# A change to a kernel

A Trainium2 kernel in raw Bass. Each change is traced through the code before it is run; then its result is given, and at the end why.

## The inputs

From the reference program:

~~~python
D_MODEL = 1024
BATCH = 1
SEQ = 256
DEPTH = 1
D_MIX = D_MODEL
CONV_CH = D_MIX // 2
CONV_WIDTH = 31
FOX_HEADS = 8
FOX_HEAD_DIM = 64
FOX_WIDTH = FOX_HEADS * FOX_HEAD_DIM
Q_BLOCK = 128
N_MEM = 256
MEM_HEADS = 4
MEM_HEAD_DIM = 128
MEM_INNER = MEM_HEADS * MEM_HEAD_DIM
D_FF = 4 * D_MODEL
EPS = 1e-6
NEG_INF = -1e30
IN_COLS = 2 * CONV_CH + 3 * FOX_WIDTH + FOX_HEADS
N_META = 16
D_MIX_2 = 2 * D_MODEL
SSD_HEAD_DIM = 64
SSD_HEADS = 24
D_SSD = SSD_HEADS * SSD_HEAD_DIM
SSD_GROUPS = 4
SSD_STATE = 128
SSD_CONV = 4
SSD_CHUNK = 128
D_XBC = D_SSD + 2 * SSD_GROUPS * SSD_STATE
D_SC = D_MIX_2 - D_SSD
SC_CONV = 3
D_IN = D_SSD + D_XBC + SSD_HEADS + 3 * D_SC
PEER_HEADS = 8
PEER_KEYS = 128
PEER_EXPERTS = PEER_KEYS * PEER_KEYS
PEER_TOPK = 16
PEER_QDIM = 256
PEER_HALF = PEER_QDIM // 2
PEER_BLOCK = 512
_drawn_inputs = setup_inputs
def setup_inputs(seed=0):
    out = dict(first_inputs(seed))
    for name, value in second_inputs(seed + 1).items():
        if name != "x":
            out[name + "_2"] = value
    return out
def setup_inputs(seed=0):
    import zlib
    import numpy as np
    out = dict(_drawn_inputs(seed))
    spreads = {}
    factors = {'conv_ln_b': 3.039, 'conv_ssd_b_2': 4.47, 'd_skip_2': 4.028, 'g_ffn_2': 3.04}
    for name, (base, spread) in spreads.items():
        noise = np.random.default_rng([zlib.crc32(name.encode()), seed]).standard_normal(out[name].shape)
        drawn = base * np.exp(spread * noise) if base else spread * noise
        out[name] = __import__('jax').numpy.asarray(drawn.astype(out[name].dtype))
    for name, factor in factors.items():
        out[name] = (out[name] * factor).astype(out[name].dtype)
    return out
~~~

## The kernel

This version passes the check below. Parts that the changes do not touch are left out, as marked.

~~~python
from contextlib import ExitStack
import numpy as np
import concourse.bass as bass
from concourse import mybir
P = 128
F32 = mybir.dt.float32
F32R = mybir.dt.float32r
U32 = mybir.dt.uint32
BF16 = mybir.dt.bfloat16
ACT = mybir.ActivationFunctionType
ALU = mybir.AluOpType
AX_X = mybir.AxisListType.X
D = 1024
KT = D // P
T = 256
# ... lines 16 to 21 stand in the diff
CT = CONV_CH // P
FOX_H, FOX_D = 8, 64
MEM_H, MEM_D = 4, 128
FF_CHUNKS = 4 * D // P
META = 16
SSD_H, SSD_D, SSD_G = 24, 64, 4
HG = SSD_H // SSD_G
GW = HG * SSD_D
D_SSD = SSD_H * SSD_D
# ... lines 31 to 57 left out
for _name, _n in (("conv_w", CT * CONV_W), ("conv_b", CT), ("ln_g", CT), ("ln_b", CT), ("ssd_w", XBC_T * 4),
                  ("ssd_b", XBC_T), ("sc_w", SC_T * 3), ("w_f", KT * FOX_H), ("w_dt", KT * SSD_H)):
# ... lines 60 to 63 left out
for _name, _n in (("b_forget", FOX_H), ("dt_bias", SSD_H), ("a_log", SSD_H), ("d_skip", SSD_H),
# ... lines 65 to 81 left out
        self.eng, self.sem, self.n = eng, sem, 0
# ... lines 83 to 88 left out
def build(nc, stream, gain_cols, cols, rows, post_gains, x, mem, meta, keys_in, out, h2_spill):
    ctx = ExitStack()
    with ctx:
        def sb(name, shape, dt=F32):
            return ctx.enter_context(nc.sbuf_tensor(name, shape, dt))
        def ps(name, shape):
            return ctx.enter_context(nc.psum_tensor(name, shape, F32))
        def sem(name):
            return ctx.enter_context(nc.semaphore(name))
        raw = sb("raw", [P, SLOTS, BLK])
        wh = sb("wh", [P, SLOTS, BLK], F32R)
        wl = sb("wl", [P, SLOTS, BLK], F32R)
        x_at = (nc.sbuf_base + 31) // 32 * 32
        X = sb("X", [P, TT, D])
# ... lines 103 to 113 stand in the diff
        stat = sb("stat", [P, 48])
        choice_at = (nc.sbuf_base + 31) // 32 * 32
        picks = sb("picks", [P, 3, T])
        numbers = sb("numbers", [P, KEYS])
        arena_at = (nc.sbuf_base + 31) // 32 * 32
        arena = sb("arena", [P, 32 * BLK])
        def at(name, shape, offset, dt=F32, base=None):
            return nc.alloc_sbuf_tensor_at(name, shape, dt, offset=(arena_at if base is None else base) + offset)
# ... lines 122 to 128 stand in the diff
        V = at("V", [P, TT, 512], 46656)
        UP = at("UP", [P, CT, CONV_W - 1 + T], 50752)
        CV = at("CV", [P, CT, T], 55328)
        SQ = at("SQ", [P, CT, T], 59424)
        xn = at("xn", [P, 3, D], 63520)
        mh = at("mh", [P, KT, T], 79904, F32R)
# ... lines 135 to 141 stand in the diff
        mixl = at("mixl", [P, 8, T], 30272, F32R)
        moh = at("moh", [P, 4, T], 38464, F32R)
        mol = at("mol", [P, 4, T], 42560, F32R)
# ... lines 145 to 159 left out
        XDT = at("XDT", [P, TT, D_SSD], 40576)
        XDD = at("XDD", [P, D_SSD], 56960)
        XDM = at("XDM", [META, D_SSD], 63104)
# ... lines 163 to 169 stand in the diff
        exs = at("exs", [P, 120], 77568)
        QP = at("QP", [P, 16, T], 8768)
        hid = at("hid", [P, AHEAD, T], 0)
# ... lines 173 to 190 left out
        peer_ah = at("peer_ah", [P, 2, T], 0, F32R, base=x_at)
        peer_al = at("peer_al", [P, 2, T], 2048, F32R, base=x_at)
# ... lines 193 to 197 left out
        AO = ps("AO", [P, 2, 512])
        M = ps("M", [P, 2, 512])
        THIN = KT * (FOX_H + SSD_H)
        thin_h = at("thin_h", [P, THIN], 0, F32R, base=choice_at)
        thin_l = at("thin_l", [P, THIN], 4 * THIN, F32R, base=choice_at)
        thin_t = at("thin_t", [SSD_H, TM], 8 * THIN, base=choice_at)
# ... lines 204 to 210 left out
        consts = sem("consts")
# ... lines 212 to 215 left out
        norm_turned, norm_hi, norm_lo = sem("norm_turned"), sem("norm_hi"), sem("norm_lo")
# ... lines 217 to 222 left out
        f_z, f_ln, logf, dec_done = sem("f_z"), sem("f_ln"), sem("logf"), sem("dec_done")
# ... lines 224 to 229 left out
        hid_prod, hid_hi, hid_lo = sem("hid_prod"), sem("hid_hi"), sem("hid_lo")
        xconv, xsilu, z_out = sem("xconv"), sem("xsilu"), sem("z_out")
        dt_prod, dt_z, dt_ln, dt_a = sem("dt_prod"), sem("dt_z"), sem("dt_ln"), sem("dt_a")
# ... lines 233 to 238 stand in the diff
            "au_done", "seg_prod", "seg_exp", "seg_m", "y_prod"))
        off_prod, off_done = sem("off_prod"), sem("off_done")
        y_add, y_skip, y_gate = sem("y_add"), sem("y_skip"), sem("y_gate")
# ... lines 242 to 261 left out
        def sc_bank(n):
            return AO[:, 1, :] if n % 2 == 0 else Y[:, 1, 512:1024]
# ... lines 264 to 288 left out
        def turn_bank(n, i, k):
# ... lines 290 to 292 left out
            return [AO[:, e, :], AO[:, 1 - e, :], M[:, 0, :], M[:, 1, :], Y[:, 0, 0:512], Y[:, 0, 512:],
                    Y[:, 1, 0:512], Y[:, 1, 512:]][i][:, 0:P]
        groups = [("first", 0, 0), ("second", 0, 0), ("second", 0, 1),
                  ("first", 1, 0), ("second", 1, 0), ("second", 1, 1)]
        FOX_GROUPS = len(groups)
        groups += [("mem", h, 0) for h in range(MEM_H)]
        def members(g):
            kind, n, m = groups[g]
            if kind == "first":
                return [(n + 2 * i, 0, P) for i in range(4)]
            if kind == "second":
                return [(n + 4 * m + 2 * i, 1, 2 * P) for i in range(2)]
            return [(n, j, 2 * P) for j in range(TT)]
        def peaks(g, first, i=None):
            o = first + 4 * (g % 2)
            return stat[:, o:o + len(members(g))] if i is None else stat[:, o + i:o + i + 1]
        def turned_bank(g):
            return Y[:, 0, 0:512] if g < FOX_GROUPS else AO[:, 0, :]
        def value_bank(g):
            return Y[:, 0, 512:] if g < FOX_GROUPS else AO[:, 1, :]
        def outputs(g):
            kind, n, m = groups[g]
            b = value_bank(g)
            if kind == "mem":
                return b[:, 0:T], moh[:, n, :], mol[:, n, :]
            r = slice(FOX_D * n, FOX_D * n + FOX_D)
            k = slice(CT, CT + 4) if kind == "first" else slice(CT + 2 * m, CT + 2 * m + 2)
            c = slice(0, P) if kind == "first" else slice(P, 2 * P)
# ... lines 321 to 323 left out
        def _(sp):
# ... lines 325 to 342 left out
            def fetch(groups, first, place):
                with sp.Fori(*groups) as i:
                    for s in range(SLOTS):
                        sp.wait_ge(split_lo, i * SLOTS + (first + s - 3))
# ... lines 347 to 365 left out
        def _(act):
# ... lines 367 to 378 left out
            def mem_scale():
                for k, (src, r, c) in enumerate(pieces()):
                    nc.scalar.activation(xn[0:r, k, :], src, ACT.Square,
                                         accum_out=stat[0:r, k:k + 1]).then_inc(norm_ss, 1)
                for k, (src, r, c) in enumerate(pieces()):
# ... lines 384 to 386 left out
            def mem_part(k, q):
                _, r, c = pieces()[k]
                g = 2 * k + q
                act.wait_ge(norm_turned, g + 1)
# ... lines 391 to 411 left out
            def evac(name, j, dest, n=T, scale=1.0, i=0, func=ACT.Copy):
                e = A_BASE[name] + j
                act.wait_ge(w_used, i * 4 + (STREAM[name] + j + 1))
                if func is ACT.Copy and type(scale) is float and scale == 1.0:
                    nc.scalar.copy(dest, AO[:, e % 2, 0:n]).then_inc(a_free, 1)
                else:
                    nc.scalar.activation(dest, AO[:, e % 2, 0:n], func, scale=scale).then_inc(a_free, 1)
# ... lines 419 to 438 left out
            for j in range(8):
                evac("qk", j, QK[:, j, :], scale=-FOX_D ** -0.5 if j < 4 else 1.0)
                split(STREAM["qk"] + 4, j)
                if j == 0:
                    thin_copy(0, FOX_H, T)
# ... lines 444 to 453 left out
            def exponents(g):
# ... lines 455 to 457 left out
                for i, (_, _, n) in enumerate(members(g)):
# ... lines 459 to 470 left out
            for s in range(8):
                if s < FOX_GROUPS:
                    exponents(s)
                if s < 4:
                    evac("mk", s, MK[:, s, :])
                if s == 7:
# ... lines 477 to 483 stand in the diff
                if 2 <= s < 7:
                    values_high(s - 2)
# ... lines 486 to 492 left out
            for c in range(CT + 1):
                if c < CT:
                    nc.scalar.activation(SQ[:, c, :], CV[:, c, :], ACT.Silu,
                                         bias=colp[:, COL["ln_b"] + c:COL["ln_b"] + c + 1],
                                         scale=colp[:, COL["ln_g"] + c:COL["ln_g"] + c + 1]).then_inc(ln_silu, 1)
                if c:
                    act.wait_ge(ln_silu, c)
                    nc.scalar.copy(mixh[:, c - 1, :], SQ[:, c - 1, :]).then_inc(ln_hi, 1)
# ... lines 501 to 541 left out
            def mlp(name, n, hid, act_, ah, func, base):
                b0 = STREAM[name]
                def hidden(s, i):
                    b = b0 if type(i) is int and i + s == 0 else b0 + 2 * s - 1
                    act.wait_ge(w_used, i * 4 + (b + 1))
                    nc.scalar.activation(hid[:, s, :], AO[:, s, 0:T], func).then_inc(a_free, 1)
                def high(s, i):
                    act.wait_ge(hid_prod, i * 2 + (base + s + 1))
# ... lines 550 to 575 left out
            for j in range(4):
                evac("xbc", j, XB[:, j, 3:], TM)
                split(STREAM["xbc"] + 4, j)
                if j == 1:
                    thin_copy(1, SSD_H, TM)
            act.wait_ge(dt_z, 2)
            step(nc.scalar.activation(dtz[0:META, 1, 0:24], dtz[0:META, 1, 0:24], ACT.Exp))
            step(nc.scalar.activation(dtz[:, 1, 24:72], dtz[:, 1, 24:72], ACT.Exp))
            step(nc.scalar.activation(rowp[:, ROW["a_log"]:ROW["a_log"] + SSD_H],
                                      rowp[:, ROW["a_log"]:ROW["a_log"] + SSD_H], ACT.Exp))
            step.wait()
            nc.scalar.activation(dtz[0:META, 1, 0:24], dtz[0:META, 1, 0:24], ACT.Ln, bias=1.0).then_inc(dt_ln, 1)
            nc.scalar.activation(dtz[:, 1, 24:72], dtz[:, 1, 24:72], ACT.Ln, bias=1.0).then_inc(dt_ln, 1)
# ... lines 589 to 625 left out
            def decays(k):
                act.wait_ge(seg_prod, k + 1)
# ... lines 628 to 678 left out
            def hidden(c, b, s, i=0):
                act.wait_ge(w_used, i * 4 + (b + 1))
                nc.scalar.activation(hid[:, c, :], AO[:, s % 2, 0:T], ACT.Gelu).then_inc(a_free, 1)
# ... lines 682 to 727 left out
            def both(c, s, i, first):
# ... lines 729 to 733 left out
                nc.scalar.activation(hid[:, c, :], AO[:, s, 0:T], ACT.Gelu).then_inc(a_free, 1)
# ... lines 735 to 771 left out
        def _(dve):
# ... lines 773 to 782 left out
            def mem_part(k, q):
# ... lines 784 to 786 left out
                for i in range(4):
                    kt = 4 * q + i
                    ins = nc.vector.scalar_tensor_tensor(
                        out=ml[:, kt, c:c + r], in0=M[:, g % 2, P * i:P * i + r],
                        scalar=gain[:, KT + kt:KT + kt + 1],
                        in1=mh[:, kt, c:c + r].bitcast(F32), op0=ALU.mult, op1=ALU.subtract)
# ... lines 793 to 798 left out
            def tile_low(n, k, first=0, last=KT):
                _, r, c = tile(n, k)
                for i in range(first, last):
                    dve.wait_ge(tile_hi, KT * (TILE_BASE[n] + TILES[n].index(k)) + (KT if k == 2 else i + 1))
                    nc.vector.scalar_tensor_tensor(
                        out=xl[:, i, c:c + r], in0=turn_bank(n, i, k)[:, 0:r],
                        scalar=gain[:, n * KT + i:n * KT + i + 1],
                        in1=xh[:, i, c:c + r].bitcast(F32), op0=ALU.mult, op1=ALU.subtract).then_inc(tile_lo, 1)
# ... lines 807 to 828 left out
            nc.vector.tensor_tensor(thin_l[:, :], colp[:, COL["w_f"]:COL["w_f"] + THIN], thin_h[:, :].bitcast(F32),
                                    ALU.subtract).then_inc(thin_lo, 1)
# ... lines 831 to 834 left out
            tap_at = {t: k for k, t in enumerate(taps)}
# ... lines 836 to 867 left out
            def forget(part):
                z8 = stat[:, 32:48].rearrange("p (j h) -> p j h", j=TT)
                zf = SQ[:, 0, 0:16].rearrange("p (j h) -> p j h", j=TT)
                if part == 0:
                    dve.wait_ge(f_prod, 1)
                    dve.wait_ge(row_in, 16)
                    bf = rowp[:, ROW["b_forget"]:ROW["b_forget"] + FOX_H]
                    step(nc.vector.tensor_tensor(zf, M[:, 0, 0:16].rearrange("p (j h) -> p j h", j=TT),
                                                 bf[:, None, :].to_broadcast([P, TT, FOX_H]), ALU.add))
                    step.wait()
                    nc.vector.scalar_tensor_tensor(out=z8, in0=zf, scalar=-1.0, in1=zf, op0=ALU.mult, op1=ALU.min)\
                        .then_inc(f_z, 1)
                    nc.vector.tensor_scalar(zf, zf, 0.0, None, ALU.min).then_inc(f_z, 1)
# ... lines 881 to 886 stand in the diff
                if j == 1:
                    forget(0)
                if 2 <= j < 6:
# ... lines 890 to 902 left out
            def probabilities(g):
# ... lines 904 to 908 left out
                nc.vector.tensor_tensor(p, p, peaks(g, 32)[:, :, None].to_broadcast([P, n, 512 // n]), ALU.mult)\
                    .then_inc(at_p, 1)
            def values_low(g):
                dve.wait_ge(at_hi, g + 1)
                src, dh, dl = outputs(g)
                nc.vector.tensor_tensor(dl, src, dh.bitcast(F32), ALU.subtract).then_inc(at_lo, 1)
# ... lines 915 to 931 left out
            nc.vector.scalar_tensor_tensor(out=CV[:, :, :], in0=AO[:, 0, 0:T][:, None, :].to_broadcast([P, CT, T]),
# ... lines 933 to 938 left out
            nc.vector.tensor_scalar(v, AO[:, 1, 0:T], 1.0 / CONV_CH, EPS, ALU.mult, ALU.add).then_inc(ln_var, 1)
# ... lines 940 to 942 left out
            nc.vector.tensor_tensor(CV[:, :, :], CV[:, :, :], v[:, None, :].to_broadcast([P, CT, T]), ALU.mult)\
                .then_inc(ln_y, 1)
            split(STREAM["wout"] + 4, 1)
            for c in range(CT):
                dve.wait_ge(ln_hi, c + 1)
                nc.vector.tensor_tensor(mixl[:, c, :], SQ[:, c, :], mixh[:, c, :].bitcast(F32), ALU.subtract)\
# ... lines 949 to 990 left out
            def mlp(name, n, hid, act_, ah, al, func, free_base, base):
# ... lines 992 to 995 left out
                def low(s, i):
                    dve.wait_ge(hid_hi, i * 2 + (base + s + 1))
                    nc.vector.tensor_tensor(al[:, s, :], act_[:, s, :], ah[:, s, :].bitcast(F32), ALU.subtract)\
# ... lines 999 to 1028 left out
            db = rowp[:, ROW["dt_bias"]:ROW["dt_bias"] + SSD_H]
            ea = rowp[:, ROW["a_log"]:ROW["a_log"] + SSD_H]
            parts = ((META, 0, 1), (P, 24, 2))
            for r, o, n in parts:
                step(nc.vector.tensor_tensor(dtz[0:r, 0, o:o + 24 * n].rearrange("p (j h) -> p j h", j=n),
                                             M[0:r, 0, o:o + 24 * n].rearrange("p (j h) -> p j h", j=n),
                                             db[0:r, None, :].to_broadcast([r, n, SSD_H]), ALU.add))
            step.wait()
            for r, o, n in parts:
                z = dtz[0:r, 0, o:o + 24 * n]
                nc.vector.scalar_tensor_tensor(out=dtz[0:r, 1, o:o + 24 * n], in0=z, scalar=-1.0, in1=z,
                                               op0=ALU.mult, op1=ALU.min).then_inc(dt_z, 1)
            dve.wait_ge(dt_ln, 2)
            for r, o, n in parts:
                step(nc.vector.scalar_tensor_tensor(out=dtz[0:r, 2, o:o + 24 * n], in0=dtz[0:r, 0, o:o + 24 * n],
                                                    scalar=0.0, in1=dtz[0:r, 1, o:o + 24 * n],
                                                    op0=ALU.max, op1=ALU.add))
            step.wait()
            for r, o, n in parts:
                nc.vector.scalar_tensor_tensor(
                    out=dtz[0:r, 3, o:o + 24 * n].rearrange("p (j h) -> p j h", j=n),
# ... lines 1050 to 1055 stand in the diff
                        src = XB[:, i * 4 + j, w:w + TM]
                        dst = XS[:, i * 4 + j, :]
                        o = COL["ssd_w"]
# ... lines 1059 to 1066 left out
            def xbc_groups(first, last):
                with dve.Fori(first, last) as i:
                    if first:
# ... lines 1070 to 1076 left out
            nc.vector.tensor_tensor(exs[0:META, 96:120], exs[0:META, 96:120], dtz[0:META, 2, 0:24], ALU.mult)\
                .then_inc(xdd_w, 1)
            nc.vector.tensor_tensor(exs[:, 48:72], exs[:, 48:72], dtz[:, 2, 24:48], ALU.mult).then_inc(xdd_w, 1)
# ... lines 1080 to 1085 left out
            def per_head(col0, g, n=HG, w=SSD_D):
                return exs[:, col0 + HG * g:col0 + HG * g + n][:, :, None].to_broadcast([P, n, w])
# ... lines 1088 to 1119 left out
            def sc_low(k):
                dve.wait_ge(sc_hi, k + 1)
                nc.vector.tensor_tensor(m2l[:, XS_T + k, :], SCX[:, SC_T + k, 0:T],
                                        m2h[:, XS_T + k, :].bitcast(F32), ALU.subtract).then_inc(sc_lo, 1)
# ... lines 1124 to 1131 left out
            def masked(c):
                dve.wait_ge(cb_prod, c + 1)
                nc.vector.tensor_tensor(CBM[:, :, :], M[:, 0, :].rearrange("p (g l) -> p g l", g=SSD_G),
                                        upper[:, None, :].to_broadcast([P, SSD_G, P]), ALU.mult).then_inc(cb_mask, 1)
# ... lines 1136 to 1140 left out
            def part(p):
                return slice(PART_COLS * p, PART_COLS * p + PART_COLS)
            def add_diagonal(c, p):
# ... lines 1144 to 1146 left out
                nc.vector.tensor_tensor(YO[c][:, part(p)], YO[c][:, part(p)], yd[:, part(p)], ALU.add)\
                    .then_inc(y_add, 1)
            def add_skip(c, p):
                dve.wait_ge(y_add, 3 * c + p + 1)
                dve.wait_ge(xd_done, c + 1)
                nc.vector.tensor_tensor(YO[c][:, part(p)], YO[c][:, part(p)], XT[:, c + 1, part(p)], ALU.add)\
# ... lines 1153 to 1219 left out
            for j in range(14):
# ... lines 1221 to 1223 left out
                for k in range(6):
                    if TURN_AT[k] == j:
                        c, q = divmod(k, 3)
                        dve.wait_ge(y_hi, k + 1)
                        nc.vector.tensor_tensor(m2l[:, 4 * q:4 * q + 4, P * c:P * c + P],
                                                M[:, k % 2, :].rearrange("p (k t) -> p k t", k=4),
                                                m2h[:, 4 * q:4 * q + 4, P * c:P * c + P].bitcast(F32),
                                                ALU.subtract).then_inc(y_lo, 1)
# ... lines 1232 to 1246 left out
            for j in range(17):
                hs = j - 1
                if hs >= 0:
                    dve.wait_ge(s_out, hs + 1)
                    for vals, top, pos in lists(hs):
                        first = step(nc.vector.max(top[:, 0:8], vals))
                if hs >= 1:
                    find_second(hs - 1, seen)
                if hs >= 0:
                    step.wait(first)
# ... lines 1257 to 1314 left out
            for j in range(TT):
                step.wait()
                for half in range(2):
                    turn(nc.vector.tensor_tensor(eqs[:, half, :, :],
                                                 PF[:, half, j, :][:, :, None].to_broadcast([P, HK, TOPK]),
                                                 ranks[:, half, :][:, None, :].to_broadcast([P, HK, TOPK]),
                                                 ALU.is_equal), 1.1)
                step.wait()
                for half in range(2):
                    e = eqs[:, half, :, :].rearrange("p (h k) a -> p h k a", h=PEER_H)
                    turn(nc.vector.tensor_tensor(
                        e, e, IB[:, j, :, half, :][:, :, None, :].to_broadcast([P, PEER_H, TOPK, TOPK]), ALU.mult), 1.1)
# ... lines 1327 to 1337 left out
            for j in range(TT):
                nc.vector.tensor_tensor(NAT[:, j, 2, :].rearrange("p (h k) -> p h k", h=PEER_H), BV[:, j, :, :],
                                        gsum[:, 1, PEER_H * j:PEER_H * j + PEER_H][:, :, None]
                                        .to_broadcast([P, PEER_H, TOPK]), ALU.mult).then_inc(top_nat, 1)
# ... lines 1342 to 1346 left out
            def one_hots(c):
# ... lines 1348 to 1350 left out
                nc.vector.tensor_tensor(hots[:, s, 0, :, :], numbers[:, None, :].to_broadcast([P, BATCH, KEYS]),
                                        picks[:, 1, c * BATCH:c * BATCH + BATCH][:, :, None]
                                        .to_broadcast([P, BATCH, KEYS]), ALU.is_equal).then_inc(hot2, 1)
# ... lines 1354 to 1369 left out
            def low_part(n, s, slot):
                dve.wait_ge(hid_hi, n + (FF_CHUNKS + 1))
                nc.vector.tensor_tensor(peer_al[:, s, :], hid[:, slot, :], peer_ah[:, s, :].bitcast(F32),
                                        ALU.subtract).then_inc(hid_lo, 1)
            def both(c, s, i, w, first):
                weigh(c, w, c + (-WIN * w))
                low_part(c, s, c)
                if not first:
# ... lines 1378 to 1412 left out
                dve.wait_ge(fin_rstd, j + 1)
                nc.vector.scalar_tensor_tensor(out=fin_x[:, j, :], in0=fin_t[:, j, :], scalar=stat[:, 12 + j:13 + j],
                                               in1=fin_g[:, :], op0=ALU.mult, op1=ALU.mult).then_inc(fin_y, 1)
# ... lines 1416 to 1436 stand in the diff
                nc.gpsimd.tensor_tensor(dst, dst, neg_half[0:dst.shape[0], :].to_broadcast(list(dst.shape)), ALU.pow)\
                    .then_inc(done, 1)
            def tile_root(n, k):
# ... lines 1440 to 1448 left out
                    inverse_root(stat[:, 12 + j:13 + j], stat[:, 4 + j:5 + j], D, post_rstd)
            norm(0)
            for k in range(TT):
# ... lines 1452 to 1462 stand in the diff
                if p == 0:
                    tile_root(4, 2)
            def bc(t, r, w=SSD_D):
                return t[:, :, None].to_broadcast([r, SSD_H, w])
            def spread_xdd(c):
                r, o, dst = (META, 96, XDM) if c == 0 else (P, 48, XDD)
                nc.gpsimd.tensor_tensor(dst[0:r, :].rearrange("p (h d) -> p h d", h=SSD_H),
                                        XT[0:r, c, :].rearrange("p (h d) -> p h d", h=SSD_H),
                                        bc(exs[0:r, o:o + 24], r), ALU.mult).then_inc(xdd_done, 1)
            def decay_inputs(k):
# ... lines 1473 to 1481 stand in the diff
                                        bc(dtz[:, 2, 24 * (c + 1):24 * (c + 2)], P), ALU.mult).then_inc(xdt_done, 1)
            def skip(c):
                nc.gpsimd.tensor_tensor(XT[:, c + 1, :].rearrange("p (h d) -> p h d", h=SSD_H),
                                        XT[:, c + 1, :].rearrange("p (h d) -> p h d", h=SSD_H),
                                        bc(rowp[:, ROW["d_skip"]:ROW["d_skip"] + SSD_H], P), ALU.mult)\
                    .then_inc(xd_done, 1)
            def group_norm(c):
                pool.wait_ge(grp_ss, 4 * c + 4)
                if c:
# ... lines 1491 to 1496 stand in the diff
            decay_inputs(1)
            pool.wait_ge(tr_out, 7)
            spread_xdt(0)
# ... lines 1500 to 1518 left out
            nc.gpsimd.iota(numbers[:, :], [[1, KEYS]], base=0, channel_multiplier=0,
# ... lines 1520 to 1524 left out
        def _(pe):
            def mm(o, a, b, start, stop):
                return nc.tensor.matmul(o, a, b, start=start, stop=stop)
# ... lines 1528 to 1535 left out
            def wide_into(o, s, rh, rl, n):
                for kt in range(KT):
                    h, l = wh[:, s, P * kt:P * kt + P], wl[:, s, P * kt:P * kt + P]
                    mm(o, h, rh[:, kt, 0:n], kt == 0, False)
                    mm(o, h, rl[:, kt, 0:n], False, False)
                    ins = mm(o, l, rh[:, kt, 0:n], False, kt == KT - 1)
                return ins
            def wide_products(s, bank, rh, rl, n):
                return wide_into(AO[:, bank, 0:n], s, rh, rl, n)
            def flat(s, outs, ah, al, offs, first, last):
                for j in range(len(outs)):
                    for n, o in enumerate(offs):
                        mm(outs[j][n], ah[j], wh[:, s, o:o + 512], first, False)
                        mm(outs[j][n], ah[j], wl[:, s, o:o + 512], False, False)
                        ins = mm(outs[j][n], al[j], wh[:, s, o:o + 512], False, last)
                return ins
            Y4 = [[Y[:, j, 0:512], Y[:, j, 512:1024]] for j in range(TT)]
            def flat_stage(name, kts, ah, al, ready):
                for i, kt in enumerate(kts[:-2]):
# ... lines 1555 to 1571 left out
            def mem_part(k, q):
# ... lines 1573 to 1577 left out
                for i in range(4):
                    kt = 4 * q + i
                    ins = nc.tensor.transpose(M[:, g % 2, P * i:P * i + r], xn[0:r, k, P * kt:P * kt + P],
                                              ident[0:r, 0:r])
                ins.then_inc(norm_turned, 1)
            def tile_turn(n, k):
# ... lines 1584 to 1586 left out
                for i in range(KT):
                    if k == 1 or (n == 4 and k == 0):
                        pe.wait_ge(tile_lo, KT * (t - 1) + (i + 1 if k == 1 else KT))
                    nc.tensor.transpose(turn_bank(n, i, k)[:, 0:r], xn[0:r, k, P * i:P * i + P],
                                        ident[0:r, 0:r]).then_inc(tile_turned, 1)
# ... lines 1592 to 1594 left out
            def first_wide(n, cols):
# ... lines 1596 to 1598 left out
                o = AO[:, e, 0:cols]
                for kt in range(KT):
                    pe.wait_ge(tile_lo, KT * (TILE_BASE[n] + len(TILES[n]) - 1) + kt + 1)
                    h, l = wh[:, s, P * kt:P * kt + P], wl[:, s, P * kt:P * kt + P]
                    mm(o, h, xh[:, kt, 0:cols], kt == 0, False)
                    mm(o, h, xl[:, kt, 0:cols], False, False)
                    ins = mm(o, l, xh[:, kt, 0:cols], False, kt == KT - 1)
                ins.then_inc(w_used, 1)
            def last_two(name, ah, al, ready=None):
                blocks = (LAST[name] - 2, LAST[name] - 1)
                for j in range(TT):
                    for n, b in enumerate(blocks):
# ... lines 1611 to 1620 left out
            def thin(at, width, n):
                o = M[0:width, 1, 0:n]
                for kt in range(KT):
                    e = slice(at + width * kt, at + width * kt + width)
                    mm(o, thin_h[:, e], xh[:, kt, 0:n], kt == 0, False)
                    mm(o, thin_l[:, e], xh[:, kt, 0:n], False, False)
                    ins = mm(o, thin_h[:, e], xl[:, kt, 0:n], False, kt == KT - 1)
                ins.then_inc(thin_prod, 1)
            def thin_turn(i, outs, width):
                pe.wait_ge(thin_out, i + 1)
                for o, r, c in outs:
                    ins = nc.tensor.transpose(o, thin_t[0:width, c:c + r], ident[0:width, 0:width])
                return ins
            pe.wait_ge(consts, 9)
# ... lines 1635 to 1639 left out
            thin(0, FOX_H, T)
            for j in range(8):
                wide("qk", j, xh, xl, T)
                if j == 0:
                    thin_turn(0, [(M[:, 0, 8 * j:8 * j + 8], P, P * j) for j in range(TT)], FOX_H).then_inc(f_prod, 1)
# ... lines 1645 to 1650 left out
            def logits(g):
                kind, e, m = groups[g]
                if g >= 2:
                    pe.wait_ge(at_exp, g - 1)
# ... lines 1655 to 1667 stand in the diff
                    else:
                        r = slice(FOX_D * e, FOX_D * e + FOX_D)
                        ins = mm(o[:, i, :], QK[r, h // 2, P * j:P * j + P], QK[r, CT + h // 2, 0:w], False, i == n - 1)
                ins.then_inc(at_logit, 1)
            def turn_back(g):
# ... lines 1673 to 1675 left out
                for i in range(4):
                    ins = nc.tensor.transpose(turned_bank(g)[:, P * i:P * i + P], att_p[:, g % 2, P * i:P * i + P],
                                              ident[:, :])
                ins.then_inc(at_turn, 1)
            def values(g):
# ... lines 1681 to 1683 left out
                for i, (h, j, w) in enumerate(members(g)):
                    vals, v = (MV, h) if groups[g][0] == "mem" else (V, h // 2)
                    for kt in range(w // P):
                        ins = mm(value_bank(g)[:, P * i:P * i + P], vals[:, kt, P * v:P * v + P],
# ... lines 1688 to 1694 stand in the diff
                    ins = mm(AO[:, bank, 0:T], ones[:, :], src[:, c, :], c == 0, c == CT - 1)
                ins.then_inc(ln_sum, 1)
            for s in range(8):
# ... lines 1698 to 1713 left out
            def mix_ready(i):
# ... lines 1715 to 1717 left out
                if i == 1:
                    pe.wait_ge(ln_sq, 1)
                    row_sums(1, SQ)
# ... lines 1721 to 1747 left out
            def mlp(name, n, ah, al, base):
# ... lines 1749 to 1754 left out
                def down(b, s, i, first, last):
                    pe.wait_ge(split_lo, i * 4 + (b + 1))
                    pe.wait_ge(hid_lo, i * 2 + (base + s + 1))
                    flat(b % SLOTS, Y4, [ah[:, s, P * j:P * j + P] for j in range(TT)],
                         [al[:, s, P * j:P * j + P] for j in range(TT)], (0, 512), first, last).then_inc(w_used, 1)
# ... lines 1760 to 1770 left out
                last_two(name, lambda k: ah[:, k, :], lambda k: al[:, k, :],
                         lambda k: pe.wait_ge(hid_lo, base + n - 1 + k))
# ... lines 1773 to 1777 left out
            thin(KT * FOX_H, SSD_H, TM)
            wide("xbc", 2, xh, xl, TM)
            thin_turn(1, [(M[0:META, 0, 0:24], META, 0)] + [(M[:, 0, 24 * (j + 1):24 * (j + 2)], P, META + P * j)
                                                            for j in range(TT)], SSD_H).then_inc(dt_prod, 1)
            wide("xbc", 3, xh, xl, TM)
            def xbc_groups(first, last):
                with pe.Fori(first, last) as i:
# ... lines 1785 to 1787 left out
            pe.wait_ge(dt_a, 2)
            a1, a2, a0 = dtz[:, 3, 24:48], dtz[:, 3, 48:72], dtz[0:META, 3, 0:24]
            mm(M[:, 1, 0:24], upper[:, :], a1, True, True)
            mm(M[:, 1, 24:48], upper[:, :], a2, True, True)
            mm(M[:, 1, 48:72], later[:, :], a1, True, True)
            mm(M[:, 1, 72:96], ones[:, :], a1, True, True)
            mm(M[0:META, 1, 96:120], later[0:META, 0:META], a0, True, True).then_inc(ac_prod, 1)
# ... lines 1795 to 1798 left out
            def turn(n):
# ... lines 1800 to 1805 left out
                for i in range(4):
                    ins = nc.tensor.transpose(M[0:r, n % 2, P * i:P * i + P], XS[:, 4 * q + i, t0:t0 + r],
                                              ident[:, :])
# ... lines 1809 to 1825 left out
            def first_state(g):
                if g >= 2:
                    pe.wait_ge(st_done, g - 1)
                mm(M[:, g % 2, 0:GW], BN[0:META, 0, P * g:P * g + P], XDM[0:META, GW * g:GW * g + GW], True, True)\
                    .then_inc(st_prod, 1)
            def second_state(g):
                if g:
                    pe.wait_ge(off_done, g)
                mm(M[:, g % 2, 0:GW], BN[:, 1, P * g:P * g + P], XDD[:, GW * g:GW * g + GW], True, True)\
# ... lines 1835 to 1837 left out
            def correlate(c):
                for g in range(SSD_G):
                    ins = mm(M[:, 0, P * g:P * g + P], XS[:, XS_T + g, tokens(c)], XS[:, XS_T + SSD_G + g, tokens(c)],
# ... lines 1841 to 1851 stand in the diff
                    pe.wait_ge(st_done, 4)
                elif c == 0:
                    pe.wait_ge(st_done, 4 + g)
# ... lines 1855 to 1860 left out
                mm(M[:, (g + 1) % 2, 0:GW], XS[:, XS_T + SSD_G + g, tokens(c)], ST[:, GW * g:GW * g + GW],
# ... lines 1862 to 1877 left out
            for k in range(16):
# ... lines 1879 to 1886 left out
                for t in range(3):
                    h = 3 * s + t
                    ins = mm(yd[:, SSD_D * h:SSD_D * h + SSD_D], MM[:, k % 2, t, :],
# ... lines 1890 to 1905 left out
            def turn_y(k):
# ... lines 1907 to 1910 left out
                for i in range(4):
                    ins = nc.tensor.transpose(M[:, k % 2, P * i:P * i + P],
                                              YO[c][:, P * (4 * q + i):P * (4 * q + i) + P], ident[:, :])
# ... lines 1914 to 1929 left out
            def scores(hs):
# ... lines 1931 to 1935 left out
                for j in range(TT):
                    ins = mm(M[:, hs % 2, P * j:P * j + P], QP[:, hs, P * j:P * j + P], keys[:, hs, :], True, True)
# ... lines 1938 to 1978 left out
            def down(n, b, s, i, first, last):
                pe.wait_ge(split_lo, i * 4 + (b + 1))
                pe.wait_ge(hid_lo, n + (FF_CHUNKS + 1))
                flat(b % SLOTS, Y4, [peer_ah[:, s, P * j:P * j + P] for j in range(TT)],
                     [peer_al[:, s, P * j:P * j + P] for j in range(TT)], (0, 512), first, last).then_inc(w_used, 1)
# ... lines 1984 to 2067 left out
~~~

## The check

Each version is built for the chip and then run in the instruction-level simulator with its race detector on. The run must end, and the outputs must be finite and agree with the reference within bounds. A version can fail by a data race, a semaphore race, a deadlock, NaN or inf, wrong values, a read of memory that it has not written, or a refusal by the build. The simulator fills memory that was never written with NaN and refuses most reads of bytes that still belong to an earlier tile.

## Change 1, to the kernel above

~~~diff
--- before.py
+++ after.py
@@ -16,6 +16,7 @@
 TT = T // P
 EPS = 1e-6
 NEG = -1e30
+MASKED = 2.0 ** 100
 SLOTS = 4
 BLK = 1024
 CONV_CH, CONV_W = 512, 31
@@ -103,11 +104,13 @@
         xh_at = (nc.sbuf_base + 31) // 32 * 32
         xh = sb("xh", [P, KT, TM], F32R)
         xl = sb("xl", [P, KT, TM], F32R)
-        ident = sb("ident", [P, P])
+        ident_r = sb("ident", [P, P], F32R)
+        ident = ident_r[:, :].bitcast(F32)
         masks_at = (nc.sbuf_base + 31) // 32 * 32
-        upper = sb("upper", [P, P])
-        later = sb("later", [P, P])
-        ones = sb("ones", [P, P])
+        upper_r = sb("upper", [P, P], F32R)
+        later_r = sb("later", [P, P], F32R)
+        ones_r = sb("ones", [P, P], F32R)
+        upper, later, ones = (t[:, :].bitcast(F32) for t in (upper_r, later_r, ones_r))
         neg_half = sb("neg_half", [P, 1])
         ranks = sb("ranks", [P, 2, TOPK], BF16)
         gain = sb("gain", [P, GAINS * KT])
@@ -122,7 +125,7 @@
         colp = at("colp", [P, N_COLS], 0)
         rowp = at("rowp", [P, N_ROWS], 2304)
         rowg = at("rowg", [P, 3, D], 8768)
-        mask = at("mask", [P, P], 21056)
+        mask = at("mask", [P, P], 21056, F32R)
         memx = at("memx", [P, TT, D], 22080)
         AG = at("AG", [P, 2 * CT, T], 30272)
         QK = at("QK", [P, 8, T], 38464)
@@ -135,7 +138,8 @@
         ml = at("ml", [P, KT, T], 88096, F32R)
         MK = at("MK", [P, 4, T], 96288)
         MV = at("MV", [P, TT, 512], 100384)
-        DEC = at("DEC", [P, FOX_H, 3, P], 104480)
+        DEC = (at("DEC", [P, FOX_H, 3, P], 104480, F32R), at("DECL", [P, FOX_H, 3, P], 63520, F32R))
+        logs = at("logs", [P, 2, 16], 59424 + 64, F32R)
         att_p = at("att_p", [P, 2, 512], 116768)
         att_pt = at("att_pt", [P, 2, 512], 120864)
         mixh = at("mixh", [P, 8, T], 22080, F32R)
@@ -163,7 +167,8 @@
         ST = at("ST", [P, D_SSD], 102432)
         YO = (at("YO0", [P, D_SSD], 63104), at("YO1", [P, D_SSD], 108576))
         CBM = at("CBM", [P, 4, P], 98336)
-        AU = at("AU", [P, 2, 3, P], 124192)
+        AU = (at("AU", [P, 2, 3, P], 124192, F32R), at("AUL", [P, 2, 3, P], 0, F32R, base=choice_at))
+        da = at("da", [P, 2, 2 * SSD_H], 78048, F32R)
         EE = at("EE", [P, 2, 3, P], 127264)
         MM = at("MM", [P, 2, 3, P], 73344)
         dtz = at("dtz", [P, 4, 72], 76416)
@@ -233,6 +238,7 @@
         sc_pad, sc_u, sc_y, sc_hi, sc_lo = (sem(n) for n in ("sc_pad", "sc_u", "sc_y", "sc_hi", "sc_lo"))
         tr_in, tr_out = sem("tr_in"), sem("tr_out")
         cb_prod, cb_mask, ac_prod, ac_exp = sem("cb_prod"), sem("cb_mask"), sem("ac_prod"), sem("ac_exp")
+        da_split = sem("da_split")
         xdd_w, xdd_done, xdt_done, xd_done = sem("xdd_w"), sem("xdd_done"), sem("xdt_done"), sem("xd_done")
         st_prod, st_done = sem("st_prod"), sem("st_done")
         au_done, seg_prod, seg_exp, seg_m, y_prod = (sem(n) for n in (
@@ -477,7 +483,7 @@
                     act.wait_ge(w_used, LAST["mv"])
                     nc.scalar.copy(MV[:, :, :], Y[:, 1, :].rearrange("p (j c) -> p j c", j=TT)).then_inc(mv_out, 1)
                     values_high(s - 2)
-                    act.wait_ge(dec_done, 3)
+                    act.wait_ge(dec_done, 6)
                     act.wait_ge(ln_xc, 1)
                     nc.scalar.activation(SQ[:, :, :], CV[:, :, :], ACT.Square).then_inc(ln_sq, 1)
                 split(STREAM["mk"] + 4, s)
@@ -881,6 +887,12 @@
                 else:
                     dve.wait_ge(f_ln, 1)
                     nc.vector.tensor_tensor(zf, z8, zf, ALU.subtract).then_inc(logf, 1)
+                    dve.wait_ge(logf, 1)
+                    z16 = SQ[:, 0, 0:16]
+                    nc.vector.tensor_copy(logs[:, 0, :], z16).then_inc(logf, 1)
+                    dve.wait_ge(logf, 2)
+                    nc.vector.tensor_tensor(logs[:, 1, :], z16, logs[:, 0, :].bitcast(F32), ALU.subtract)\
+                        .then_inc(logf, 1)
             for j in range(8):
                 split(STREAM["qk"] + 4, j)
                 some_taps(3 if 2 <= j < 6 else 5)
@@ -1050,6 +1062,11 @@
                     in0=dtz[0:r, 2, o:o + 24 * n].rearrange("p (j h) -> p j h", j=n), scalar=-1.0,
                     in1=ea[0:r, None, :].to_broadcast([r, n, SSD_H]), op0=ALU.mult, op1=ALU.mult)\
                     .then_inc(dt_a, 1)
+            dve.wait_ge(dt_a, 2)
+            nc.vector.tensor_copy(da[:, 0, :], dtz[:, 3, 24:72]).then_inc(da_split, 1)
+            dve.wait_ge(da_split, 1)
+            nc.vector.tensor_tensor(da[:, 1, :], dtz[:, 3, 24:72], da[:, 0, :].bitcast(F32), ALU.subtract)\
+                .then_inc(da_split, 1)
             def conv4(i):
                 for w in range(4):
                     for j in range(4):
@@ -1416,21 +1433,21 @@
         @block.gpsimd
         def _(pool):
             step = Steps(pool, pool_step)
-            nc.gpsimd.memset(ones[:, :], 1.0).then_inc(consts, 1)
-            nc.gpsimd.memset(ident[:, :], 0.0).then_inc(consts, 1)
+            nc.gpsimd.memset(ones_r[:, :], 1.0).then_inc(consts, 1)
+            nc.gpsimd.memset(ident_r[:, :], 0.0).then_inc(consts, 1)
             nc.gpsimd.memset(mask[:, :], 0.0).then_inc(consts, 1)
             nc.gpsimd.memset(neg_half[:, :], -0.5).then_inc(consts, 1)
             nc.gpsimd.iota(ranks[:, :, :], [[-1, 2], [1, TOPK]], base=1, channel_multiplier=0,
                            allow_small_or_imprecise_dtypes=True).then_inc(consts, 1)
             pool.wait_ge(consts, 5)
-            nc.gpsimd.affine_select(out=ident[:, :], in_=ident[:, :], pattern=[[-1, P]], compare_op=ALU.not_equal,
+            nc.gpsimd.affine_select(out=ident_r[:, :], in_=ident[:, :], pattern=[[-1, P]], compare_op=ALU.not_equal,
                                     fill=1.0, base=0, channel_multiplier=1).then_inc(consts, 1)
-            nc.gpsimd.affine_select(out=upper[:, :], in_=ones[:, :], pattern=[[1, P]], compare_op=ALU.is_ge,
+            nc.gpsimd.affine_select(out=upper_r[:, :], in_=ones[:, :], pattern=[[1, P]], compare_op=ALU.is_ge,
                                     fill=0.0, base=0, channel_multiplier=-1).then_inc(consts, 1)
-            nc.gpsimd.affine_select(out=later[:, :], in_=ones[:, :], pattern=[[-1, P]], compare_op=ALU.is_gt,
+            nc.gpsimd.affine_select(out=later_r[:, :], in_=ones[:, :], pattern=[[-1, P]], compare_op=ALU.is_gt,
                                     fill=0.0, base=0, channel_multiplier=1).then_inc(consts, 1)
-            nc.gpsimd.affine_select(out=mask[:, :], in_=mask[:, :], pattern=[[-1, P]], compare_op=ALU.is_ge,
-                                    fill=-NEG, base=0, channel_multiplier=1).then_inc(consts, 1)
+            nc.gpsimd.affine_select(out=mask[:, :], in_=mask[:, :].bitcast(F32), pattern=[[-1, P]], compare_op=ALU.is_ge,
+                                    fill=MASKED, base=0, channel_multiplier=1).then_inc(consts, 1)
             def inverse_root(dst, src, n, done):
                 step(nc.gpsimd.tensor_scalar(dst, src, 1.0 / n, EPS, ALU.mult, ALU.add))
                 step.wait()
@@ -1452,11 +1469,14 @@
                 pool.wait_ge(norm_ss, k + 1)
                 inverse_root(stat[:, 8 + k:9 + k], stat[:, k:k + 1], D, norm_rstd)
             pool.wait_ge(consts, 9)
-            pool.wait_ge(logf, 1)
-            zf = SQ[:, 0, 0:16].rearrange("p (j h) -> p j h", j=TT)
-            for n, (j, m) in enumerate(((0, later), (1, ones), (1, later))):
-                nc.gpsimd.tensor_tensor(DEC[:, :, n, :], zf[:, j, :][:, :, None].to_broadcast([P, FOX_H, P]),
-                                        m[:, None, :].to_broadcast([P, FOX_H, P]), ALU.mult).then_inc(dec_done, 1)
+            for part in range(2):
+                pool.wait_ge(logf, 2 + part)
+                if part:
+                    pool.wait_ge(norm_turned, 4)
+                z = logs[:, part, :].bitcast(F32).rearrange("p (j h) -> p j h", j=TT)
+                for n, (j, m) in enumerate(((0, later), (1, ones), (1, later))):
+                    nc.gpsimd.tensor_tensor(DEC[part][:, :, n, :], z[:, j, :][:, :, None].to_broadcast([P, FOX_H, P]),
+                                            m[:, None, :].to_broadcast([P, FOX_H, P]), ALU.mult).then_inc(dec_done, 1)
             for p in range(3):
                 post(p)
                 norm(2 + p)
@@ -1473,9 +1493,10 @@
                 c, s = divmod(k, 8)
                 if k >= 2:
                     pool.wait_ge(seg_prod, k - 1)
-                a = dtz[:, 3, 24 * (c + 1) + 3 * s:24 * (c + 1) + 3 * s + 3]
-                nc.gpsimd.tensor_tensor(AU[:, k % 2, :, :], a[:, :, None].to_broadcast([P, 3, P]),
-                                        upper[:, None, :].to_broadcast([P, 3, P]), ALU.mult).then_inc(au_done, 1)
+                for part in range(2):
+                    a = da[:, part, 24 * c + 3 * s:24 * c + 3 * s + 3].bitcast(F32)
+                    nc.gpsimd.tensor_tensor(AU[part][:, k % 2, :, :], a[:, :, None].to_broadcast([P, 3, P]),
+                                            upper[:, None, :].to_broadcast([P, 3, P]), ALU.mult).then_inc(au_done, 1)
             def spread_xdt(c):
                 nc.gpsimd.tensor_tensor(XDT[:, c, :].rearrange("p (h d) -> p h d", h=SSD_H),
                                         XT[:, c + 1, :].rearrange("p (h d) -> p h d", h=SSD_H),
@@ -1491,6 +1512,7 @@
                     pool.wait_ge(grp_y, 4 * c)
                 inverse_root(stat[:, 28:32], stat[:, 24:28], GW, grp_rstd)
             pool.wait_ge(xdd_w, 2)
+            pool.wait_ge(da_split, 2)
             pool.wait_ge(tr_out, 3)
             spread_xdd(0)
             decay_inputs(0)
@@ -1655,13 +1677,14 @@
                 n, w = len(members(g)), members(g)[0][2]
                 o = M[:, g % 2, :].rearrange("p (n k) -> p n k", n=n)
                 if kind != "mem":
-                    d = DEC[:, :, :, :].rearrange("p (a e) n k -> p e a n k", e=2)[:, e, 2 * m:2 * m + n, :, :]
-                    if kind == "first":
-                        mm(o, upper[:, :], d[:, :, 0, :], True, False)
-                    else:
-                        mm(o, upper[:, :], d[:, :, 1:3, :].rearrange("p a n k -> p a (n k)"), True, False)
-                        mm(o[:, :, 0:P], ones[:, :], d[:, :, 0, :], False, False)
-                    mm(o[:, :, w - P:], ident[:, :], mask[:, None, :].to_broadcast([P, n, P]), False, False)
+                    for part in range(2):
+                        d = DEC[part][:, :, :, :].rearrange("p (a e) n k -> p e a n k", e=2)[:, e, 2 * m:2 * m + n, :, :]
+                        if kind == "first":
+                            mm(o, upper_r[:, :], d[:, :, 0, :], part == 0, False)
+                        else:
+                            mm(o, upper_r[:, :], d[:, :, 1:3, :].rearrange("p a n k -> p a (n k)"), part == 0, False)
+                            mm(o[:, :, 0:P], ones_r[:, :], d[:, :, 0, :], False, False)
+                    mm(o[:, :, w - P:], ident_r[:, :], mask[:, None, :].to_broadcast([P, n, P]), False, False)
                 for i, (h, j, w) in enumerate(members(g)):
                     if kind == "mem":
                         ins = mm(o[:, i, :], MQ[:, h, P * j:P * j + P], MK[:, h, :], True, True)
@@ -1688,7 +1711,7 @@
                                  att_pt[:, g % 2, w * i + P * kt:w * i + P * kt + P], kt == 0, kt == w // P - 1)
                 ins.then_inc(at_pv, 1)
             pe.wait_ge(norm_lo, 4)
-            pe.wait_ge(dec_done, 3)
+            pe.wait_ge(dec_done, 6)
             pe.wait_ge(a_free, A_BASE["qk"] + 8)
             def row_sums(bank, src):
                 for c in range(CT):
@@ -1841,11 +1864,13 @@
                              True, True)
                 ins.then_inc(cb_prod, 1)
             def seg(k):
-                pe.wait_ge(au_done, k + 1)
+                pe.wait_ge(au_done, 2 * k + 2)
                 if k:
                     pe.wait_ge(seg_exp, k)
-                mm(AO[:, 0, 0:3 * P], later[:, :], AU[:, k % 2, :, :].rearrange("p a b -> p (a b)"),
-                   True, True).then_inc(seg_prod, 1)
+                for part in range(2):
+                    ins = mm(AO[:, 0, 0:3 * P], later_r[:, :], AU[part][:, k % 2, :, :].rearrange("p a b -> p (a b)"),
+                             part == 0, part == 1)
+                ins.then_inc(seg_prod, 1)
             def from_state(c, g):
                 if c == 0 and g == 0:
                     pe.wait_ge(cb_mask, 1)
~~~

### Trace

1. Hunks in order.
 - Constants: `MASKED = 2.0 ** 100`.
 - `ident`, `upper`, `later`, `ones` become F32R tensors of the same size, with F32 views under the old names.
 - `mask` becomes F32R at 21056.
 - `DEC` becomes a pair: F32R at 104480 and `DECL` at 63520. `logs` is new at 59488.
 - `AU` becomes a pair: 124192 and `AUL` at `choice_at`. `da` is new at 78048.
 - Semaphore `da_split` is new.
 - ACT waits `dec_done` 6 before the `SQ` square.
 - DVE `forget` writes `logs` hi and lo, with `logf` rising to 3.
 - DVE writes `da` hi and lo.
 - Pool constants are written through the F32R names.
 - Pool decay loop makes two parts, six `dec_done`.
 - Pool `decay_inputs` makes two parts, two `au_done` per k.
 - Pool waits `da_split` 2.
 - PE `logits` runs two F32R parts.
 - PE waits `dec_done` 6.
 - PE `seg` accumulates two parts and waits `au_done` 2k+2.

2. Views. `upper, later, ones = (t[:, :].bitcast(F32) for ...)` yields three APs. Old uses such as `ident[0:r, 0:r]` and `upper[:, None, :]` index an AP; the kernel already does this with `bf[:, None, :]`. The tensors keep their size, so `choice_at` aliases do not move. Transposes still see F32 data and F32 `ident`.

3. Constants. `ones_r`, `ident_r` and `mask` are memset, Pool waits `consts` 5, then four selects raise it to 9. The counts do not change, so `pe.wait_ge(consts, 9)` still means all written. Is any value inexact after F32R rounding? 0, 1 and 2^100 are powers of two or zero, and 2^100 is about 1.27e30, close to the old 1e30. Pool writes SBUF only. The printed lines show no earlier Pool write to F32R, and the Trainium skill does not say whether a select may take F32 in and F32R out. This stays a small build risk.

4. `logs` bytes. `SQ` starts at 59424 and `zf` takes 64 bytes, to 59488. `logs` is 2·16·4 = 128 bytes, 59488 to 59616, which is `SQ[:, 0, 16:48]`. Who overwrites it? The first printed later writer is ACT's `Square` into `SQ`, now behind `dec_done` 6, after Pool's last read. Any left-out full write to `SQ` in this window would also have destroyed `zf`, which lived there until `dec_done` 3.

5. `logf` chain. DVE subtracts into `zf` (1), waits 1, copies to `logs[:, 0]` (2), waits 2, subtracts into `logs[:, 1]` (3). The Trainium skill's VectorE page says that back-to-back operations need a semaphore for a same-engine read-after-write; both reads have one. Pool part 0 waits 2 and part 1 waits 3. While Pool reads row 0, DVE writes row 1: disjoint bytes. All `logf` increments come from DVE in a waited chain, so neither threshold can be met by the wrong one.

6. `DECL` against `xn`. `xn` is 3·1024·4 = 12288 bytes, 63520 to 75808; `DECL` is 8·3·128·4 = 12288, the same bytes. Does a transpose of memory rows still read `xn`? In `mem_part`, g = 2k+q and each call ends with `ins.then_inc(norm_turned, 1)`; with two pieces and two halves the last g is 3, count 4. Pool waits `norm_turned` 4 before part 1. The Trainium skill's TensorE page states that matmuls start and complete in program order, so the earlier tile's transposes, which precede the reuse of `xn` for memory, are finished as well. ACT's memory-scaling writes of `xn` precede those transposes. Closed.

7. Later writers of `xn`. The next norm works on x after the mixer output, which needs attention values, which need `at_logit` and so the `DECL` reads. That chain orders the next write. The interval 63520 to 75808 meets no printed attention buffer: `SQ` ends at 63520 and `mh` starts at 79904. The place of `MQ` is left out; a gap of 4096 bytes at 75808 exists, so nothing printed puts it in `xn`.

8. Can the new Pool wait deadlock? Part 1 needs PE's four memory transpose groups. Their inverse roots are made earlier in Pool's own stream, by `pool.wait_ge(norm_ss, k + 1)` and `inverse_root`. PE waits `norm_lo` 4 before `dec_done`, so it issued these transposes before it needs Pool. ACT's wait for 6 sits at s = 7, after its memory scaling. DVE's `logf` 3 depends on `f_ln`, on itself and on what DVE waits for before it, none of which needs `dec_done`. No cycle.

9. `dec_done`. Two parts times three gives 6, matching both printed waits. Pool's order is free, since only the full total is waited on.

10. `logits`, trip g = 0, "first": n = 4, w = 128. Part 0 covers all 512 columns with start True, part 1 adds with start False, the mask adds, then four QK products add, the last stopping. For g = 1, "second": n = 2, w = 256; the (n k) product of part 0 covers 512 columns with start True, then the `ones_r` product adds to the first 128 of each member, and part 1 repeats without start. So the PSUM page's `first_mm` is used once per group in bank `M[:, g % 2]`. Both operands of each decay and mask product are F32R; QK remains F32 on both sides. The mem branch is untouched.

11. Accuracy. hi + lo carries the log value to about twice the F32R mantissa, and multiplying by 0 or 1 is exact in `DEC`. The mask product is exact and finite. Masked logits are huge and positive in a negated scale, as before. No wrong-value route appears.

12. `da`. `exs` ends at 77568 + 480 = 78048; `da` takes 2·48·4 = 384, to 78432. `dtz[:, 3, 24:72]` is written on all 128 partitions and `dt_a` 2 is waited. `da` row 0 rises to `da_split` 1, waited before the residual. Pool waits 2 before `decay_inputs(0)`. The index changes from 24(c+1)+3s in `dtz` to 24c+3s in `da`, whose column 0 is `dtz` column 24: k = 0 gives 0 to 3, k = 9 gives 27 to 30, k = 15 gives 45 to 48. All right. Whether a buffer in left-out lines starts below 78432 cannot be settled. The printed list shows none.

13. `AUL` at `choice_at`: 3072 bytes, equal to `picks`. `thin_h` and `thin_l` occupy 0 to 2048 and `thin_t` 2048 to 3136. Is `thin_t` still being read? The last reader is `thin_turn(1)`, which raises `dt_prod`; DVE's dt work follows and leads to `dt_a` and `da_split` 2, which Pool awaits. The thin products precede it on PE. `picks` belongs to the expert phase, after the y results and hence after `seg` reads. `numbers` starts at 3072, outside.

14. `seg`. Pool raises `au_done` 2 per k. PE waits 2 at k = 0, 12 at k = 5, 32 at k = 15. PE increments `seg_prod` once, on the second product, so Pool's k−1 wait still protects buffer k % 2 in both halves. k = 2 waits 1: k = 0's products are done. `AO[:, 0, 0:384]` starts at part 0 and stops at part 1, within one bank, and `seg_exp` k guards reuse.

15. Weighing. The riskiest new access is `DECL` over `xn`, closed by `pool.wait_ge(norm_turned, 4)`; next is `AUL` over `thin_t`, closed by `pool.wait_ge(da_split, 2)`. Remaining doubts are the F32R writes by Pool and unseen neighbours of `da`. The forecast is that the version passes.

Verdict before the run: it passes the check (chance of passing: 80 in 100).

### Result

The version was refused by the build.

~~~text
AssertionError: memset: ap has dtype dt.float32r, which MEMSET cannot write (the compiler back end fails NEFF generation with NCC_IXCG864, an ISA check); memset a float32 bitcast of the access pattern instead, ap.bitcast(dt.float32), which fills it with the constant's float32 bits (a float32r matmul truncates the low 12 mantissa bits of whatever the tile holds)
  line 2088, in kernel: build(nc, ap["in_stream"], ap["in_gains"], ap["in_cols"], ap["in_rows"], ap["in_post"], ap["in_x"],
  line 1433, in build: @block.gpsimd
  line 1436, in _: nc.gpsimd.memset(ones_r[:, :], 1.0).then_inc(consts, 1)
~~~

## Trying a fix

The message refuses `nc.gpsimd.memset(ones_r[:, :], 1.0)` at line 1436, because MEMSET cannot write dtype float32r. Line 1433 opens the Pool block and line 2088 is the call of `build`. Change 1 set this off by declaring `ones_r` as F32R and pointing the memset at it. The build stops at the first memset, but the next one writes `ident_r` and the third writes `mask`, which `at("mask", [P, P], 21056, F32R)` also turned into F32R, so both carry the same slip. Step 3 doubted the selects' dtypes and passed over the memsets. The repair must fill the same bytes through float32 access patterns: the views `ones` and `ident` exist, and `mask` needs a bitcast. The tensors stay F32R for the matmuls. The message names MEMSET alone, so the selects stay.

~~~diff
--- before.py
+++ after.py
@@ -1434,7 +1434,7 @@
         def _(pool):
             step = Steps(pool, pool_step)
-            nc.gpsimd.memset(ones_r[:, :], 1.0).then_inc(consts, 1)
-            nc.gpsimd.memset(ident_r[:, :], 0.0).then_inc(consts, 1)
-            nc.gpsimd.memset(mask[:, :], 0.0).then_inc(consts, 1)
+            nc.gpsimd.memset(ones[:, :], 1.0).then_inc(consts, 1)
+            nc.gpsimd.memset(ident[:, :], 0.0).then_inc(consts, 1)
+            nc.gpsimd.memset(mask[:, :].bitcast(F32), 0.0).then_inc(consts, 1)
             nc.gpsimd.memset(neg_half[:, :], -0.5).then_inc(consts, 1)
             nc.gpsimd.iota(ranks[:, :, :], [[-1, 2], [1, TOPK]], base=1, channel_multiplier=0,
~~~

All three memsets now write float32 patterns over the same bytes, and `consts` still reaches 5 and then 9. The constants 1.0 and 0.0 have zero low mantissa bits, so truncation in a float32r matmul leaves them exact. No space is added. The remaining risk is a fault that the early refusal hid: the selects' F32R outputs, the shape of an F32R matmul, or a left-out buffer under `da`, `logs` or the two low halves. Chance of passing: 70 in 100.

The patched version passed the check.

The run confirms that the three float32 memsets build and that the rest of change 1, the `affine_select` writes with F32R output included, passes; the patched version was not run on a chip. The patch cures the fault for the check: the same bytes are filled through a legal operand type, and neither order nor any part of the change is given up. No run tested the `ident` and `mask` hunks alone; the need for them follows from the message's rule, which holds for any memset of a float32r access pattern.

## Why change 1 failed

The rule that decides the case comes from the build's message: a memset may not write through a float32r access pattern, and the same bytes have to be filled through a float32 bitcast of it. Before the change `ones` and `ident` took the default `dt=F32` of `sb`, and `mask` that of `at`, which is what protected the same memsets.

On a chip. The build refuses this version, so no program exists and nothing reaches a chip.

The trace in hindsight. Step 3 went wrong. It looked at "`ones_r`, `ident_r` and `mask` are memset" but tested only counts and values, and aimed its legality doubt at the select, which the patched version keeps. That a memset may fill an F32R operand was assumed without checking. Step 15 carried the doubt as "the F32R writes by Pool", yet ranked `DECL` over `xn` as the riskiest access.

The printed diff showed the three memsets gaining an F32R operand, and the old lines showed them only on F32 tiles; checking each instruction's output dtype, opcode by opcode, would have raised them as an open question beside the selects, and the build's message then settles it for the memset.

Steps 5, 6, 9, 12 and 14 hold on a recount: `logf` 3, `DECL` at 63520 to 75808, `dec_done` 6, `da` at 78048 to 78432, `au_done` 2k+2. The patched version keeps all of them.

To carry over. When a change retypes a tile to float32r, check the output dtype of every instruction that fills it, opcode by opcode: a memset must write it through a float32 bitcast, while the `affine_select` writes here were accepted as float32r.
